# A change to a kernel

A Trainium2 kernel in raw Bass. Each change is traced through the code before it is run; then its result is given, and at the end why.

## The inputs

From the reference program:

~~~python
D_MODEL = 1024
BATCH = 1
SEQ = 256
DEPTH = 1
DEC_BATCH = 8
DEC_SEQ = 8
PAST_LEN = 2048
PAGE_SIZE = 128
MIX_WIDTH = D_MODEL
MOBA_HEADS = 8
MOBA_HEAD_DIM = 64
D_MOBA = MOBA_HEADS * MOBA_HEAD_DIM
MOBA_BLOCK = 256
MOBA_TOPK = 3
Q_BLOCK = 32
ROPE_THETA = 500000.0
ROPE_DIMS = MOBA_HEAD_DIM // 4
GLA_HEADS = 4
GLA_DK = 64
GLA_DV = 128
D_GLA_K = GLA_HEADS * GLA_DK
D_GLA = GLA_HEADS * GLA_DV
GLA_GATE_RANK = 16
GLA_GATE_NORM = 16.0
GLA_CHUNK = 64
D_FF = 2816
N_SUBLAYERS = 3
ALPHA = (2.0 * DEPTH) ** 0.25
BETA = (8.0 * DEPTH) ** -0.25
LN_EPS = 1e-5
RMS_EPS = 1e-6
MIX_COLS = (D_MOBA, D_MOBA, D_MOBA, D_GLA_K, D_GLA_K, D_GLA, D_GLA, GLA_GATE_RANK)
MIX_SPLITS = tuple(int(s) for s in np.cumsum(MIX_COLS)[:-1])
D_MIX_IN = int(sum(MIX_COLS))
kernel_name = 'hybrid_moba_gla_macaron_step'
_drawn_inputs = setup_inputs
def setup_inputs(seed: int = 0) -> dict:
    key = jax.random.key(seed)
    ks = jax.random.split(key, 21)
    n_pages = PAST_LEN // PAGE_SIZE
    n_phys = (DEC_BATCH * n_pages * 5) // 4
    def nrm(k, shape, scale):
        return jax.random.normal(k, shape, jnp.float32) * scale
    page_table = jax.random.permutation(ks[5], n_phys)[:DEC_BATCH * n_pages]
    page_table = page_table.reshape(DEC_BATCH, n_pages).astype(jnp.int32)
    return {
        'x_prompt': nrm(ks[0], (BATCH, SEQ, D_MODEL), 1.0),
        'x_sample': nrm(ks[1], (DEC_BATCH, DEC_SEQ, D_MODEL), 1.0),
        'cache_k': nrm(ks[2], (DEPTH, n_phys, PAGE_SIZE, MOBA_HEADS, MOBA_HEAD_DIM), 1.0),
        'cache_v': nrm(ks[3], (DEPTH, n_phys, PAGE_SIZE, MOBA_HEADS, MOBA_HEAD_DIM), 1.0),
        'state_gla': nrm(ks[4], (DEPTH, DEC_BATCH, GLA_HEADS, GLA_DK, GLA_DV), 1.0),
        'page_table': page_table,
        'c_prompt': nrm(ks[6], (BATCH, D_MODEL), 1.0),
        'c_sample': nrm(ks[7], (DEC_BATCH, D_MODEL), 1.0),
        'w_ada': nrm(ks[8], (DEPTH, D_MODEL, 3 * N_SUBLAYERS * D_MODEL), 0.5 * D_MODEL ** -0.5),
        'b_ada': nrm(ks[9], (DEPTH, 3 * N_SUBLAYERS * D_MODEL), 0.01),
        'ln_g': 1.0 + nrm(ks[10], (DEPTH, N_SUBLAYERS, D_MODEL), 0.01),
        'ln_b': nrm(ks[11], (DEPTH, N_SUBLAYERS, D_MODEL), 0.01),
        'w_ffn1_in': nrm(ks[12], (DEPTH, D_MODEL, 2 * D_FF), D_MODEL ** -0.5),
        'w_ffn1_out': nrm(ks[13], (DEPTH, D_FF, D_MODEL), BETA * D_FF ** -0.5),
        'w_mix_in': nrm(ks[14], (DEPTH, D_MODEL, D_MIX_IN), D_MODEL ** -0.5),
        'w_gk_up': nrm(ks[15], (DEPTH, GLA_GATE_RANK, D_GLA_K), GLA_GATE_RANK ** -0.5),
        'b_gk': nrm(ks[16], (DEPTH, D_GLA_K), 0.1),
        'gla_norm_g': 1.0 + nrm(ks[17], (DEPTH, GLA_DV), 0.01),
        'w_mix_out': nrm(ks[18], (DEPTH, MIX_WIDTH, D_MODEL), BETA * MIX_WIDTH ** -0.5),
        'w_ffn2_in': nrm(ks[19], (DEPTH, D_MODEL, 2 * D_FF), D_MODEL ** -0.5),
        'w_ffn2_out': nrm(ks[20], (DEPTH, D_FF, D_MODEL), BETA * D_FF ** -0.5),
    }
def setup_inputs(seed=0):
    import zlib
    import numpy as np
    out = dict(_drawn_inputs(seed))
    spreads = {}
    factors = {'ln_g': 3.106, 'gla_norm_g': 200.0, 'cache_v': 15.89, 'ln_b': 5.512, 'cache_k': 4.979}
    for name, (base, spread) in spreads.items():
        noise = np.random.default_rng([zlib.crc32(name.encode()), seed]).standard_normal(out[name].shape)
        drawn = base * np.exp(spread * noise) if base else spread * noise
        out[name] = __import__('jax').numpy.asarray(drawn.astype(out[name].dtype))
    for name, factor in factors.items():
        out[name] = (out[name] * factor).astype(out[name].dtype)
    return out
~~~

## The kernel

This version passes the check below. Parts that the changes do not touch are left out, as marked.

~~~python
from contextlib import ExitStack
import numpy as np
import concourse.bass as bass
from concourse import mybir
F32 = mybir.dt.float32
F32R = mybir.dt.float32r
I32 = mybir.dt.int32
ALU = mybir.AluOpType
ACT = mybir.ActivationFunctionType
X_AXIS = mybir.AxisListType.X
P = 128
D = 1024
KT = D // P
S = 256
NB, T = 8, 8
NS = NB * T
N = S + NS
TILES = [(0, P), (P, P), (S, NS)]
FF = 2816
FC = FF // P
H, HD = 8, 64
HP = H // 2
# ... lines 23 to 39 left out
NPAIR = NB // 2
# ... lines 41 to 47 left out
A1, F1, O1, A2, MI, MO, F2, O2, END = 0, 8, 52, 68, 74, 86, 90, 112, 128
MI_TILES = [0, 1, 2, 3, 6, 7, 4, 5, 8, 9, 10, 11]
EARLY_SLOT = (2, 1)
MO_BANKS = [0, 3, 5, 0]
READ = {"F1": 1, "O1": 23, "MI": 31, "MO": 43, "F2": 47, "O2": 69}
def landed_need(n):
    if MO <= n < MO + 2:
        return 32
    return 32 * sum(1 for m in range(n % R, n + 1, R) if not MO <= m < MO + 2)
# ... lines 57 to 114 left out
for _i in range(NPAIR):
    _m = 4 * _i + 3
    FILLS += point_fills(_m) + point_fills(_m + 1)
    if _i:
        PAGE_GROUPS += [("v", _i - 1, g, 1) for g in range(4)]
        FILLS += [("pick", _i - 1)]
    FILLS += [("p", _i, q) for q in range(5)]
    for _j in range(4):
        if _i + 1 < NPAIR:
# ... lines 124 to 127 left out
PAGE_GROUPS += [("v", NPAIR - 1, g, 1) for g in range(4)]
FILLS += [("pick", NPAIR - 1)]
# ... lines 130 to 135 left out
    queue, last, buf, before = [(MI + x) % R for x in range(R)] + [IN_H], {}, [], []
# ... lines 137 to 167 left out
def shape_constants():
    p = np.arange(P)
    parts = {}
    parts["ident"] = np.eye(P)
# ... lines 172 to 197 left out
    own = np.full((P, NPAIR, NS), NEG)
    for r in range(P):
        for i in range(NPAIR):
# ... lines 201 to 205 left out
    f = np.arange(HP * 2 * T)[None]
# ... lines 207 to 234 left out
def layer_kernel(nc, a, o):
    ctx = ExitStack()
    with ctx:
        def sb(name, shape, dt=F32, where=ctx):
            return where.enter_context(nc.sbuf_tensor(name, shape, dt))
        def sem(name):
            return ctx.enter_context(nc.semaphore(name))
# ... lines 242 to 250 left out
        kT = sb("kT", [P, 2, HP, 512])
# ... lines 252 to 258 left out
        Hh = sb("Hh", [P, KT, N], F32R)
        Hl = sb("Hl", [P, KT, N], F32R)
        mod = sb("mod", [P, NM * KT, NC])
        cpk = sb("cpk", [P, KT, 32])
        arow = sb("arow", [P, 2, 256])
# ... lines 264 to 275 left out
        Qz = sb("Qz", [P, NB, HP, 32])
        knew = sb("knew", [P, HP, NS])
# ... lines 278 to 289 left out
            M = sb("M", [P, NCH, N], F32, mixer)
            W = sb("W", [P, WORK], F32, mixer)
            small = sb("small", [P, 192], F32, mixer)
        B = [ctx.enter_context(nc.psum_tensor(f"B{i}", [P, 512], F32)) for i in range(8)]
        OB = 2
        low_mo = Gh[:, :, :].rearrange("p c n -> p (c n)")[:, SLOT:2 * SLOT]
        def split_view(t, n, kind):
            v = t[:, wbuf(n), :]
            if n == MO + 1 and t is wl:
                v = low_mo
            if kind == "ffn_in":
                return v.rearrange("p (a k f) -> p a k f", a=2, k=KT)
            if kind == "wide":
                return v.rearrange("p (k f) -> p k f", k=KT)
            if kind == "ffn_out":
                return v[:, 0:11 * P].rearrange("p (k f) -> p k f", k=11)
            raise ValueError(kind)
        def raw_view(n):
            if n == MO:
                return M[:, :, :].rearrange("p c n -> p (c n)")[:, 0:SLOT]
            return W[:, 0:SLOT] if n == MO + 1 else raw[:, n % R, :]
        def landing(n):
            return landed_mo[n - MO] if MO <= n < MO + 2 else landed[n % R]
        def page_at(b, j):
            if b == IN_H:
                half = (pages_h, pages_l)[j // 2][:, HP:KT, :].rearrange("p c n -> p (c n)")
                return half[:, 512 * (j % 2):512 * (j % 2) + 512]
            if b == IN_M:
                return M[:, :, :].rearrange("p c n -> p (c n)")[:, 512 * j:512 * j + 512]
# ... lines 319 to 324 stand in the diff
        def cut(w):
            taken[0] += w
            assert taken[0] <= WORK
            return W[:, taken[0] - w:taken[0]]
        vn = cut(3 * 512).rearrange("p (t f) -> p t f", t=3)
        att = cut(3 * 512).rearrange("p (t h i) -> p t h i", t=3, h=GH)
        vgn = cut(3 * 512).rearrange("p (t f) -> p t f", t=3)
        kn = cut(3 * 512).rearrange("p (t f) -> p t f", t=3)
        st = cut(NB * GP * GV).rearrange("p (b c v) -> p b c v", b=NB, c=GP)
        stp = cut(GP * GV).rearrange("p (c v) -> p c v", c=GP)
        bb = cut(2 * N).rearrange("p (c n) -> p c n", c=2)
        Zf = Z[:, :, :].rearrange("p k n -> p (k n)")
        pp = [Zf[:, 384 * i:384 * (i + 1)] for i in range(4)]
        ppT = [Zf[:, 384 * i:384 * (i + 1)] for i in (4, 5)]
        tD, tE, tQ, tK = [Zf[:, 640 * i:640 * (i + 1)].rearrange("p (c n) -> p c n", c=2) for i in range(4)]
        att01 = M[:, CV:CV + 4, :].rearrange("p c n -> p (c n)")[:, 0:512].rearrange("p (h i) -> p h i", h=GH)
        masked = st[:, :, :, :].rearrange("p b c v -> p (b c v)")[:, 0:1024].rearrange("p (t h i) -> p t h i", t=2, h=GH)
        kdn = kn[:, :, 0:256]
        kdm = kn[0:NS, 0:2, 256:512]
        gv = Zf[:, 0:4 * N]
        gtmp = M[:, CQG:CQG + 4, :].rearrange("p c n -> p (c n)")
        gsq = [sg[:, 0, :], hf[:, 0, :], sg[:, 1, :], hf[:, 1, :]]
        prob_own, PT_own, om = arow[:, 0, 0:P], arow[:, 0, P:2 * P], arow[:, 1, :]
        qgT, kgT, ggT = M[:, CQG:CQG + 2, :], M[:, CKG:CKG + 2, :], M[:, CGG:CGG + 4, :]
        eb = rstd[:, 0:2 * NS].rearrange("p (c n) -> p c n", c=2)
        gate, rank, bmax, nbias, sums = (small[:, 0:8], small[:, 8:16], small[:, 16:25], small[:, 25:34],
                                         small[:, 34:43])
        mneg, ssum, rinv = small[:, 43:44], small[:, 44:45], small[:, 45:46]
        wins, ties = [small[:, 64 + 64 * x:128 + 64 * x].rearrange("p (n m) -> p n m", n=NBLK) for x in range(2)]
        own_mask = C("own").rearrange("p (i s) -> p i s", i=NPAIR)
        tie_mask = C("tie").rearrange("p (n m) -> p n m", n=NBLK)
        gmask = C("gmask").rearrange("p (l i) -> p l i", l=5)
        landed = [sem(f"landed_{i}") for i in range(R)]
        landed_mo = [sem(f"landed_mo_{i}") for i in range(2)]
        page_landed = [sem(f"page_landed_{i}") for i in range(GROUPS + 3)]
        hi_ready, lo_ready = sem("hi_ready"), sem("lo_ready")
        used = sem("used")
        s_c, s_prm, s_x, s_cst = sem("c_landed"), sem("prm_landed"), sem("x_landed"), sem("cst_landed")
        s_early = sem("early_cst_landed")
        s_gla, s_pg = sem("gla_landed"), sem("pages_landed")
        act_step, dve_step, pool_step = sem("act_step"), sem("dve_step"), sem("pool_step")
        c_sig, c_silu, c_T, c_ready, c_zero = sem("c_sig"), sem("c_silu"), sem("c_T"), sem("c_ready"), sem("c_zero")
        prm_T, x_T, x_copied = sem("prm_T"), sem("x_T"), sem("x_copied")
        out_read = sem("out_read")
        ada_row, ada_comb = sem("ada_row"), sem("ada_comb")
        hs_ready, h_ready, hh_ready, hl_ready = sem("hs_ready"), sem("h_ready"), sem("hh_ready"), sem("hl_ready")
        sig_ready, g_ready = sem("sig_ready"), sem("g_ready")
        z_ready, zsum_ready = sem("z_ready"), sem("zsum_ready")
        mean_ready, d_ready, sq_ready, sq_used = sem("mean_ready"), sem("d_ready"), sem("sq_ready"), sem("sq_used")
        std_ready = sem("std_ready")
        rg_hi, rg_lo, mi_sig = sem("rg_hi"), sem("rg_lo"), sem("mi_sig")
        roped, mod_ready = sem("roped"), sem("mod_ready")
        new_ready = sem("new_ready")
        ps_max, ps_exp, ps_norm, po_hi = sem("ps_max"), sem("ps_exp"), sem("ps_norm"), sem("po_hi")
        g_abs, g_ln, g_D, g_e, g_qk = sem("g_abs"), sem("g_ln"), sem("g_D"), sem("g_e"), sem("g_qk")
        g_eb, kd_diff, g_kd, kd_ready, att_ready = (sem("g_eb"), sem("kd_diff"), sem("g_kd"), sem("kd_ready"),
                                                    sem("att_ready"))
        go_sq, go_r, go_o, go_hi, go_done = sem("go_sq"), sem("go_r"), sem("go_o"), sem("go_hi"), sem("go_done")
        x_scaled, x_final, rows_zero = sem("x_scaled"), sem("x_final"), sem("rows_zero")
        sp_half, km_ready = sem("sp_half"), sem("km_ready")
        q_zero, q_ready, pad_zero = sem("q_zero"), sem("q_ready"), sem("pad_zero")
# ... lines 386 to 391 stand in the diff
        Y_BANKS = [B[4], B[5], B[6], B[0], B[1], B[2]]
        Y_GROUPS = [(half, t) for half in range(2) for t in range(3)]
        Y_ON_ACT = (3, 5)
        def y_copies(n, act):
            return sum(1 for m in range(n + 1) if (m in Y_ON_ACT) == act)
        class Steps:
            def __init__(self, eng, s):
                self.eng, self.s, self.base, self.k = eng, s, 0, 0
            def __call__(self, ins):
                ins.then_inc(self.s, 1)
                self.k += 1
                self.eng.wait_ge(self.s, self.base + self.k)
        class At:
            def __init__(self, n0=0, i=0, step=0):
                self.n0, self.i = n0 + i * step, None
            def __call__(self, f, off=0):
                return f(self.n0 + off)
        def split_through(n):
            return parts_before(n + 1)
        block = ctx.enter_context(nc.Block())
        @block.sync
        def _(sp):
            ada = a["w_ada"].rearrange("(k p) f -> p k f", p=P)
            ffn_in = [a[w].rearrange("(k p) (h f) -> p k h f", p=P, h=2) for w in ("w_ffn1_in", "w_ffn2_in")]
            ffn_out = [a[w].rearrange("(k p) f -> p k f", p=P) for w in ("w_ffn1_out", "w_ffn2_out")]
            mix_in = a["w_mix_in"].rearrange("(k p) f -> p k f", p=P)
            mix_out = a["w_mix_out"].rearrange("(k p) f -> p k f", p=P)
            def wait_used(n):
                kind, i, g, bi = PAGE_GROUPS[n]
# ... lines 421 to 424 left out
            def wait_free(t):
                n = t.n0
                if n == MO:
                    wait_used(LAST_GROUP[IN_M])
                elif n == MO + 1:
                    wait_used(LAST_GROUP[IN_W])
                elif MO + 2 <= n < F2 + 2:
                    wait_used(LAST_GROUP[n % R])
                elif n >= R and is_ada(n - R):
                    sp.wait_ge(used, n - R + 1)
                elif n >= R:
                    sp.wait_ge(lo_ready, t(split_through, -R))
            def load_wide(t, src, c):
# ... lines 438 to 440 left out
                for ks in (slice(0, 4), slice(4, 8)):
# ... lines 442 to 464 left out
            def load_pages(n):
# ... lines 466 to 474 left out
                elif b == IN_H:
                    sp.wait_ge(used, MI + 12)
# ... lines 477 to 492 left out
            sp.dma_start(xn[0:NS, 2, :], a["x_sample"]).then_inc(s_x, 16)
# ... lines 494 to 513 left out
            for n in range(len(PAGE_GROUPS)):
                for k in range(2):
                    if n == len(PAGE_GROUPS) - 8 + 3 * k:
                        load_wide(At(MO + k), mix_out, 256 * k)
                load_pages(n)
            for k in range(2, 4):
                load_wide(At(MO + k), mix_out, 256 * k)
            for k in range(2):
                load_ffn_in(At(F2 + k), ffn_in[1], P * k)
            for i in range(5):
                for j in range(4):
                    load_ffn_in(At(F2 + 2 + j, i, 4), ffn_in[1], i * 512 + P * (2 + j))
# ... lines 526 to 528 left out
            for n, (half, t) in enumerate(Y_GROUPS):
# ... lines 530 to 534 left out
                fs = slice(512 * half, 512 * half + 512)
                dst = o["y_prompt"][t0:t0 + tn, fs] if t < 2 else o["y_sample"][:, fs]
                sp.dma_start(dst, xn[0:tn, t, fs]).then_inc(y_stored, 16)
# ... lines 538 to 540 left out
        def _(pe):
            ident = C("ident")
# ... lines 543 to 546 left out
            def product(out, t, high, low, xh, xl, start, stop, low_waited):
# ... lines 548 to 553 left out
                for k, w in enumerate(low):
                    m = pe.matmul(out, w, xh[k], start=False, stop=stop and k == last)
                return m
            def first_slot(t, kind, b0, s):
                vh, vl = split_view(wh, t.n0, kind), split_view(wl, t.n0, kind)
# ... lines 559 to 561 left out
                for h in range(2):
                    for k in range(KT):
# ... lines 564 to 566 left out
                        pe.matmul(B[b0 + h][:, 0:N], part(vh, h, k), Hh[:, k, :], start=(k == 0), stop=False)
                        pe.matmul(B[b0 + h][:, 0:N], part(vh, h, k), Hl[:, k, :], start=False, stop=False)
                wait_low(t)
                for h in range(2):
                    for k in range(KT):
                        m = pe.matmul(B[b0 + h][:, 0:N], part(vl, h, k), Hh[:, k, :], start=False, stop=(k == KT - 1))
                m.then_inc(used, 1)
            def pair_slot(t, kind, b0):
                vh, vl = split_view(wh, t.n0, kind), split_view(wl, t.n0, kind)
                wait_high(t)
                xh, xl = [Hh[:, k, :] for k in range(KT)], [Hl[:, k, :] for k in range(KT)]
                for h in range(2):
                    if kind == "ffn_in":
                        high, low = [vh[:, h, k, :] for k in range(KT)], [vl[:, h, k, :] for k in range(KT)]
                    else:
                        fs = slice(h * P, (h + 1) * P)
                        high, low = [vh[:, k, fs] for k in range(KT)], [vl[:, k, fs] for k in range(KT)]
                    m = product(B[b0 + h][:, 0:N], t, high, low, xh, xl, True, True, h == 1)
                m.then_inc(used, 1)
            def early_slot(k):
                t = At(MO + k)
                vh, vl = split_view(wh, t.n0, "wide"), split_view(wl, t.n0, "wide")
                parts = [(c, 0, N) for c in range(HP, KT)] + [(c, 0, S) for c in range(HP)]
                wait_high(t)
                for h in range(2):
                    for c, lo, hi in parts:
                        out, w = B[MO_BANKS[k] + h][:, lo:hi], vh[:, c, h * P:(h + 1) * P]
                        pe.matmul(out, w, Hh[:, c, lo:hi], start=(c == HP), stop=False)
                        pe.matmul(out, w, Hl[:, c, lo:hi], start=False, stop=False)
                wait_low(t)
                for h in range(2):
                    for c, lo, hi in parts:
                        pe.matmul(B[MO_BANKS[k] + h][:, lo:hi], vl[:, c, h * P:(h + 1) * P], Hh[:, c, lo:hi],
                                  start=False, stop=False)
# ... lines 601 to 613 stand in the diff
                ks = range(11 * half, 11 * half + 11)
                product(B[bank][:, 0:N], t, [vh[:, k, :] for k in range(11)], [vl[:, k, :] for k in range(11)],
                        [Gh[:, k, :] for k in ks], [Gl[:, k, :] for k in ks],
                        half == 0, half == 1, False).then_inc(used, 1)
            def ada_slot(n):
                pair, half = divmod(ADA_AT[n], 2)
                v = raw[:, n % R, :].rearrange("p (k f) -> p k f", k=4)
                if half == 0 and pair >= 2:
                    pe.wait_ge(ada_row, pair - 1)
                pe.wait_ge(landed[n % R], landed_need(n))
                for k in range(4):
                    m = pe.matmul(B[4 + pair % 2][32 * k:32 * k + 32, :], cpk[:, 4 * half + k, :], v[:, k, :],
                                  start=(half == 0), stop=(half == 1))
                m.then_inc(used, 1)
            def ada_turn(pair, bank, tile):
                pe.wait_ge(ada_row, pair + 1)
                for h in range(4):
                    col = NC * (tile + h)
                    m = pe.matmul(B[bank][:, col:col + NC], arow[:, h // 2, h % 2 * P:(h % 2 + 1) * P],
                                  C("comb"), start=True, stop=True)
                m.then_inc(ada_comb, 1)
            def hidden_out(base, read):
                for i in range(4):
                    for j in range(4):
                        if j % 2 == 0:
                            pe.wait_ge(out_read, i * 2 + (read + j // 2 - 1))
                        hidden_slot(At(base + j, i, 4), j % 2, j // 2)
            def keep_busy(bank, n):
                for _ in range(n):
                    pe.matmul(bank[:, :], ident, cst[:, 0:512], start=True, stop=True)
# ... lines 644 to 659 left out
            def x_tile(k):
# ... lines 661 to 664 left out
                for t, (t0, tn) in enumerate(TILES):
                    m = pe.transpose(B[(2 + k) % 4][:, t0:t0 + tn], xn[0:tn, t, k * P:(k + 1) * P],
                                     ident[0:tn, 0:tn])
# ... lines 668 to 670 left out
            for k in range(KT):
                m = pe.transpose(B[0][:, NC * k:NC * (k + 1)], crow[:, k * P:(k + 1) * P], ident[0:NC, 0:NC])
            m.then_inc(c_T, 1)
            pe.wait_ge(c_ready, 1)
            for k in range(8):
                ada_slot(A1 + k)
                if k == 4:
                    pe.wait_ge(s_prm, 16 * len(PRM_ROWS))
                    pe.transpose(B[1][:, 0:NPRM], prow[:, :], ident[0:NPRM, 0:NPRM]).then_inc(prm_T, 1)
# ... lines 680 to 714 left out
            def turn_bank(key):
# ... lines 716 to 721 left out
                return tb(key)
# ... lines 723 to 730 left out
            def turn_keys(i, j, bi):
                at = wait_pages(("k", i, j, bi))
                for p in range(4):
                    bank = turn_bank(("k", i, j, bi, p))
                    for c in range(HP):
                        m = pe.transpose(bank[:, c * P:(c + 1) * P], at[p][:, c * P:(c + 1) * P], ident)
                    m.then_inc(tp_filled, 1)
            def scores(i, j):
                if 4 * i + j >= 2:
                    pe.wait_ge(s_act, 4 * i + j - 1)
                for bi in range(2):
                    wait_act(("k", i, j, bi, 3))
                    wait_dve(("k", i, j, bi, 3))
                    for c in range(HP):
# ... lines 745 to 747 left out
            def own_scores(i):
                bank = turn_bank(("own", i))
                for bi in range(2):
                    for c in range(HP):
                        m = pe.matmul(bank[32 * c:32 * c + 32, 0:NS], Qz[:, 2 * i + bi, c, :], knew[:, c, :],
                                      start=(bi == 0), stop=(bi == 1))
                m.then_inc(tp_filled, 1)
            def turn_probs(i):
                for q in range(5):
                    bank = turn_bank(("p", i, q))
                    pe.wait_ge(exp_done, 9 * i + min(2 * q + 2, 9))
                    if q < 4:
                        for p in range(4):
                            at = (4 * q + p) * P
                            m = pe.transpose(bank[:, p * P:(p + 1) * P], prob[:, at:at + P], ident)
                    else:
                        m = pe.transpose(bank[:, 0:P], prob_own, ident)
                    m.then_inc(tp_filled, 1)
            def values(i, bi, g):
                out = B[OB][:, bi * P:(bi + 1) * P]
# ... lines 768 to 775 left out
                for p in range(4):
                    for c in range(HP):
# ... lines 778 to 780 left out
                if g == 3:
                    wait_dve(("p", i, 4))
                    for c in range(HP):
# ... lines 784 to 786 left out
            def pick_heads(i):
                bank = turn_bank(("pick", i))
                pe.wait_ge(om_ready, i + 1)
                for bi in range(2):
                    m = pe.matmul(bank[:, 0:HP * 2 * T], om[:, bi * P:(bi + 1) * P], C("sel"), start=(bi == 0),
                                  stop=(bi == 1))
                m.then_inc(tp_filled, 1)
            def prompt_scores(h):
                bank = turn_bank(("ps", h))
                rows = slice(HD * (h % 2), HD * (h % 2) + HD)
# ... lines 797 to 799 left out
            def turn_prompt(h):
                bank = turn_bank(("pt", h))
                pe.wait_ge(ps_norm, h + 1)
                for c in range(3):
                    m = pe.transpose(bank[:, c * P:(c + 1) * P], pp[h % 4][:, c * P:(c + 1) * P], ident)
                m.then_inc(tp_filled, 1)
            def prompt_values(c):
                bank = turn_bank(("po", c))
                wait_act(("pt", 2 * c + 1))
                for hh in range(2):
                    o_ = bank[HD * hh:HD * hh + HD, :]
                    vs, pT = slice((2 * c + hh) * HD, (2 * c + hh + 1) * HD), ppT[hh]
# ... lines 812 to 815 left out
            def level(lv):
# ... lines 817 to 819 left out
                for t in tiles:
                    t0 = TILES[t][0]
                    i0 = t0 if lv < 5 else P
                    for h in range(GH):
                        rows = slice(GK * (h % 2), GK * (h % 2) + GK)
# ... lines 825 to 829 left out
                if lv == 0:
                    banks = [turn_bank(("ga2", odd)) for odd in range(2)]
                    for h in range(GH):
                        rows = slice(GK * (h % 2), GK * (h % 2) + GK)
                        m = pe.matmul(banks[h % 2][0:NS, h // 2 * P:h // 2 * P + NS], tK[rows, h // 2, S:N],
# ... lines 835 to 837 left out
            def gla_out(h):
# ... lines 839 to 842 left out
                rows, c, vs = slice(GK * (h % 2), GK * (h % 2) + GK), h // 2, slice(h * GV, (h + 1) * GV)
# ... lines 844 to 846 left out
                pe.matmul(out[:, S:N], vgn[:, 2, vs], att[:, 2, h, 0:NS], start=True, stop=False)
                for b in range(NB):
                    bs = slice(S + T * b, S + T * (b + 1))
# ... lines 850 to 855 left out
            def turn_kd():
                bank = turn_bank(("kd", 0))
                pe.wait_ge(kd_ready, 1)
                for t in range(2):
                    for c in range(GP):
                        m = pe.transpose(bank[:, 256 * t + c * P:256 * t + (c + 1) * P],
                                         tK[:, c, t * P:(t + 1) * P], ident)
                m.then_inc(tp_filled, 1)
                bank = turn_bank(("kd", 1))
                for c in range(GP):
                    m = pe.transpose(bank[0:NS, c * P:(c + 1) * P], tK[:, c, S:N], ident)
                m.then_inc(tp_filled, 1)
            def state_prompt():
                bank = turn_bank(("sp",))
                wait_act(("kd", 0))
                for c in range(GP):
                    cs = slice(c * 256, (c + 1) * 256)
# ... lines 873 to 876 left out
            def state_sample(b):
                bank = turn_bank(("ss", b))
                pe.wait_ge(km_ready, b + 1)
                for c in range(GP):
                    cs = slice(c * 256, (c + 1) * 256)
                    m = pe.matmul(bank[:, cs], kdm[:, b % 2, c * P:(c + 1) * P], vgn[0:NS, 2, cs],
# ... lines 883 to 909 left out
            def gates():
# ... lines 911 to 913 left out
                for k in range(KT):
                    pe.matmul(rg[0:RANK, 0:N], wrgh[:, k, :], Hh[:, k, :], start=(k == 0), stop=False)
                    pe.matmul(rg[0:RANK, 0:N], wrgh[:, k, :], Hl[:, k, :], start=False, stop=False)
                    m = pe.matmul(rg[0:RANK, 0:N], wrgl[:, k, :], Hh[:, k, :], start=False, stop=(k == KT - 1))
# ... lines 918 to 928 left out
            def turn_back(name, base):
                for t, (t0, tn) in enumerate(TILES):
                    bank = turn_bank((name, t))
                    for x in range(4):
                        m = pe.transpose(bank[0:tn, x * P:(x + 1) * P], M[:, base + x, t0:t0 + tn], ident)
# ... lines 934 to 982 left out
            for i in range(NPAIR):
                m0 = 4 * i + 3
                point(m0)
                if i:
                    for g in range(4):
                        values(i - 1, 1, g)
                point(m0 + 1)
                if i:
                    pick_heads(i - 1)
                turn_probs(i)
                for j in range(4):
                    if i + 1 < NPAIR:
                        if j == 3:
                            own_scores(i + 1)
                        turn_keys(i + 1, j, 0)
                        turn_keys(i + 1, j, 1)
                    if i == NPAIR - 1 and j == EARLY_SLOT[0]:
                        pe.wait_ge(go_done, 1)
                        wait_dve(("po", HP - 1))
                        early_slot(0)
                    values(i, 0, j)
                    if i + 1 < NPAIR:
                        if j < 2:
                            point(m0 + 2 + j)
                        scores(i + 1, j)
            for g in range(4):
                if g == EARLY_SLOT[1]:
                    early_slot(1)
                values(NPAIR - 1, 1, g)
            pick_heads(NPAIR - 1)
# ... lines 1013 to 1018 stand in the diff
            norm_mean(1)
            norm_var(1)
            keep_busy(B[2], 12)
            pe.wait_ge(out_read, READ["F2"])
            first_slot(At(F2), "ffn_in", 0, 2)
            pair_slot(At(F2 + 1), "ffn_in", 2)
            for i in range(5):
                for j in range(4):
                    pe.wait_ge(out_read, i * 4 + (READ["F2"] + j + 1))
                    pair_slot(At(F2 + 2 + j, i, 4), "ffn_in", 2 * (j % 2))
            pe.wait_ge(g_ready, 2 * FC)
            hidden_out(O2, READ["O2"])
            norm_mean(2)
            norm_var(2)
            keep_busy(B[2], 6)
            for n, (half, t) in enumerate(Y_GROUPS):
                t0, tn = TILES[t]
                for k in range(4 * half, 4 * half + 4):
                    if t == 0:
                        pe.wait_ge(x_final, k + 1)
                    m = pe.transpose(Y_BANKS[n][0:tn, (k % 4) * P:(k % 4 + 1) * P], X[:, k, t0:t0 + tn], ident)
                m.then_inc(y_T, 1)
        @block.scalar
        def _(act):
            step = Steps(act, act_step)
            def act_(out, in_, func=ACT.Copy, **kw):
                return act.activation(out, in_, func, **kw)
            def high(t):
                n = t.n0
                act.wait_ge(landing(n), landed_need(n))
                if before_refill(n):
                    act.wait_ge(used, before_refill(n))
                act_(wh[:, wbuf(n), :], raw_view(n)).then_inc(hi_ready, 1)
            def round_input(s, lo=0, hi=KT):
                src = scaled if s else Z
                act.wait_ge(hs_ready, s + 1 + (1 if s or lo else 0))
                act_(Hh[:, lo:hi, S:N], src[:, lo:hi, S:N]).then_inc(hh_ready, 1)
                for k in range(lo, hi):
                    act.wait_ge(h_ready, KT * s + k + 1)
                    if s:
                        act_(Hh[:, k, 0:S], src[:, k, 0:S], ACT.Identity, bias=mod[:, 3 * s * KT + k, 0:1]
                             ).then_inc(hh_ready, 1)
                    else:
                        act_(Hh[:, k, 0:S], src[:, k, 0:S]).then_inc(hh_ready, 1)
# ... lines 1063 to 1079 left out
            def ada_rows(pair, last):
                act.wait_ge(used, last + 1)
                if pair >= 1:
                    act.wait_ge(ada_comb, pair)
                act_(arow[:, :, :].rearrange("p a f -> p (a f)"), B[4 + pair % 2][:, :]).then_inc(ada_row, 1)
# ... lines 1085 to 1097 left out
            for i in range(11):
                for j in range(2):
                    act.wait_ge(used, F1 + 4 * i + 2 * j + 1)
# ... lines 1101 to 1119 left out
            def keys_act(i, j, bi):
                for p in range(4):
                    key = ("k", i, j, bi, p)
                    if on_act(key):
# ... lines 1124 to 1126 left out
                        else:
                            act.wait_ge(used, MI + 12)
                        act_(kT[:, bi, :, p * P:(p + 1) * P], tb(key).rearrange("p (c s) -> p c s", c=HP)
# ... lines 1130 to 1135 left out
            def exps(i, lo, hi):
# ... lines 1137 to 1142 left out
                for n in range(lo, hi):
                    v = prob[:, BLK * n:BLK * (n + 1)] if n < NBLK else prob_own[:, 0:NS]
                    act_(v, v, ACT.Exp, scale=HD ** -0.5, bias=nbias[:, n:n + 1],
                         accum_out=sums[:, n:n + 1]).then_inc(exp_done, 1)
            def probs_act(i):
                for q in (2, 3):
# ... lines 1149 to 1151 left out
                    act_(PT[:, 4 * q:4 * q + 4, :], tb(("p", i, q)).rearrange("p (k s) -> p k s", k=4)
                         ).then_inc(tp_act, 1)
            def out_high(i):
                wait_fill(("pick", i))
                act_(Hh[:, 0:HP, S + 2 * T * i:S + 2 * T * (i + 1)],
                     tb(("pick", i))[:, 0:HP * 2 * T].rearrange("p (c s) -> p c s", c=HP)).then_inc(o_hi, 1)
# ... lines 1158 to 1163 left out
            def prompt_high(c):
                wait_fill(("po", c))
                act_(Hh[:, c, 0:S], tb(("po", c))[:, 0:S]).then_inc(po_hi, 1)
            def prompt_turned(h):
# ... lines 1168 to 1170 left out
                act_(ppT[h % 2], tb(("pt", h))[:, 0:3 * P]).then_inc(tp_act, 1)
# ... lines 1172 to 1179 left out
            def mix(k):
# ... lines 1181 to 1193 left out
                if k in (13, 14):
                    for h in (2 * (k - 13), 2 * (k - 13) + 1):
                        wait_fill(("go", h))
                        act_(gsq[h], tb(("go", h))[:, 0:N], ACT.Square).then_inc(go_sq, 1)
                if k == 14:
                    act.wait_ge(stored, 4 * 16)
                    wait_fill(("kd", 0))
                    act_(kdn[:, 0:2, :], tb(("kd", 0)).rearrange("p (t f) -> p t f", t=2)).then_inc(tp_act, 1)
                    wait_fill(("kd", 1))
                    act_(kdn[0:NS, 2, :], tb(("kd", 1))[0:NS, 0:256]).then_inc(tp_act, 1)
                if k == 15:
                    wait_fill(("sp",))
                    src = tb(("sp",)).rearrange("p (c h v) -> p c h v", c=GP, h=2)
# ... lines 1207 to 1212 left out
                if k == 18:
                    act.wait_ge(go_o, 1)
                    act.wait_ge(v_used, v_index(2, 0, 3) + 1)
                    act_(Hh[:, HP:KT, :].rearrange("p c n -> p (c n)"), gtmp).then_inc(go_hi, 1)
            def turned_back(name, dst):
                for t, (_, tn) in enumerate(TILES):
                    wait_fill((name, t))
                    if name == "nv" and t == 2:
                        act_(vnew[0:NS, :], tb((name, t))[0:NS, :]).then_inc(new_ready, 1)
                    act_(dst[0:tn, t, :], tb((name, t))[0:tn, :]).then_inc(tp_act, 1)
            for n in range(12):
                act.wait_ge(used, MI + n + 1)
# ... lines 1225 to 1233 left out
                if n == 0:
                    wait_fill(("rg",))
                    act_(hf[0:RANK, 0, :], tb(("rg",))[0:RANK, 0:N]).then_inc(tp_act, 1)
# ... lines 1237 to 1242 left out
                if n == 4:
                    act.wait_ge(roped, 4)
                    act.wait_ge(q_zero, 1)
                    for hh in range(2):
                        for bi in range(2):
                            rows = slice(HD * hh, HD * hh + HD)
                            act_(Qz[rows, :, :, :].rearrange("p (i two) c s -> p two i c s", two=2
                                                             )[:, bi, :, :, 16 * bi + T * hh:16 * bi + T * hh + T],
                                 M[rows, CQ:CQ + HP, S:N].rearrange("p c (i two t) -> p two i c t", two=2, t=T)[:, bi]
                                 ).then_inc(q_ready, 1)
                if n == 5:
                    act.wait_ge(roped, 8)
                    act_(knew[:, :, :], M[:, CK:CK + HP, S:N]).then_inc(new_ready, 1)
# ... lines 1256 to 1263 left out
            for odd in range(2):
                wait_fill(("ga", 5, odd))
                act_(att01.rearrange("p (h two) i -> p two h i", two=2)[:, odd],
                     tb(("ga", 5, odd))[:, 0:2 * P].rearrange("p (h i) -> p h i", h=GP)).then_inc(tp_act, 1)
# ... lines 1268 to 1288 left out
            for i in range(NPAIR):
# ... lines 1290 to 1296 left out
                if i + 1 < NPAIR:
# ... lines 1298 to 1303 left out
            act.wait_ge(s_out, 8 * NPAIR)
            high(At(MO))
            high(At(MO + 1))
            out_high(NPAIR - 1)
            for k in range(4):
                high(At(MO + k + 2))
# ... lines 1310 to 1312 left out
            for k in range(2):
                act.wait_ge(used, F2 + k + 1)
                act_(sg[:, k, :], B[2 * k][:, 0:N], ACT.Sigmoid).then_inc(sig_ready, 1)
                high(At(F2 + k + 2))
            for i in range(5):
                for j in range(4):
                    act.wait_ge(used, At(F2 + 2 + j, i, 4)(lambda m: m + 1))
                    act.wait_ge(out_read, i * 4 + (READ["F2"] + j + 1))
                    act_(sg[:, j % 2, :], B[2 * (j % 2)][:, 0:N], ACT.Sigmoid).then_inc(sig_ready, 1)
                    high(At(F2 + 4 + j, i, 4))
# ... lines 1323 to 1339 left out
        def _(dve):
# ... lines 1341 to 1343 left out
            def low(t):
                n = t.n0
                dve.wait_ge(hi_ready, t(split_through))
                if before_refill(n):
                    dve.wait_ge(used, before_refill(n))
                dst = low_mo if n == MO + 1 else wl[:, wbuf(n), :]
                dve.tensor_tensor(dst, raw_view(n), f32(wh[:, wbuf(n), :]), ALU.subtract
                                  ).then_inc(lo_ready, 1)
# ... lines 1352 to 1371 left out
            def modulate(s, lo=0, hi=KT):
# ... lines 1373 to 1375 left out
                if s:
                    r = rstd[:, S:N].unsqueeze(1).broadcast_to([P, KT, NS])
# ... lines 1378 to 1390 left out
                def rest(k):
                    dve.wait_ge(hh_ready, rounded(s, k))
                    hh = f32(Hh[:, k, 0:S])
                    if s:
                        m = dve.scalar_tensor_tensor(out=Hl[:, k, 0:S], in0=dst[:, k, 0:S],
                                                     scalar=mod[:, 3 * s * KT + k, 0:1], in1=hh, op0=ALU.add,
                                                     op1=ALU.subtract)
                    else:
                        m = dve.tensor_tensor(Hl[:, k, 0:S], dst[:, k, 0:S], hh, ALU.subtract)
# ... lines 1400 to 1404 left out
                dve.tensor_tensor(Hl[:, lo:hi, S:N], dst[:, lo:hi, S:N], f32(Hh[:, lo:hi, S:N]), ALU.subtract
# ... lines 1406 to 1469 left out
            low(At(F1))
            low(At(F1 + 2))
            for i in range(11):
                for j in range(2):
                    dve.wait_ge(sig_ready, i * 2 + (j + 1))
                    hidden(i * 2 + j, j, i * 2 + (READ["F1"] + j + 1))
                    low(At(F1 + 2 * j + 4 if 2 * i + j < 20 else O1 + j, i if 2 * i + j < 20 else 0, 4))
# ... lines 1477 to 1485 left out
            for i in range(4):
                for j in range(4):
                    if j % 2:
                        dve.wait_ge(used, At(O1 + j, i, 4)(lambda m: m + 1))
                        residual(i * 2 + j // 2, B[j // 2], 2, True, i * 2 + (READ["O1"] + j // 2 + 1))
                    if 4 * i + j < 14:
                        low(At(O1 + j + 2, i, 4))
            norm(0)
            modulate(1)
            low(At(MI))
            low(At(MI + 1))
# ... lines 1497 to 1506 left out
            def keys_dve(i, j, bi):
                for p in range(4):
                    key = ("k", i, j, bi, p)
                    if not on_act(key):
# ... lines 1511 to 1513 left out
                        dve.tensor_copy(kT[:, bi, :, p * P:(p + 1) * P], tb(key).rearrange("p (c s) -> p c s", c=HP)
# ... lines 1515 to 1521 left out
            def own(i):
                n = FILL_AT[("own", i)]
                wait_fill(("own", i))
                dst = prob_own[:, 0:NS]
                dve.tensor_tensor(dst, tb(("own", i))[:, 0:NS], own_mask[:, i, :], ALU.add).then_inc(tp_dve, 1)
# ... lines 1527 to 1552 left out
            def probs_dve(i, q):
# ... lines 1554 to 1556 left out
                if q < 4:
                    dst, src = PT[:, 4 * q:4 * q + 4, :], tb(("p", i, q)).rearrange("p (k s) -> p k s", k=4)
                else:
                    dst, src = PT_own, tb(("p", i, q))[:, 0:P]
                dve.tensor_copy(dst, src).then_inc(tp_dve, 1)
            def own_heads(i):
                dve.wait_ge(pv_out, 2 * i + 2)
                dve.wait_ge(rinv_ready, i + 1)
                if i >= 1:
                    wait_fill(("pick", i - 1))
                dve.scalar_tensor_tensor(out=om, in0=B[OB][:, 0:256], scalar=rinv, in1=C("diag"), op0=ALU.mult,
                                         op1=ALU.mult).then_inc(om_ready, 1)
            def out_low(i):
                dve.wait_ge(o_hi, i + 1)
                ts = slice(S + 2 * T * i, S + 2 * T * (i + 1))
                dve.tensor_tensor(Hl[:, 0:HP, ts], tb(("pick", i))[:, 0:HP * 2 * T].rearrange("p (c s) -> p c s", c=HP),
                                  f32(Hh[:, 0:HP, ts]), ALU.subtract).then_inc(tp_dve, 1)
            def prompt_max(h):
# ... lines 1575 to 1579 left out
                dve.tensor_tensor(pr, tb(("ps", h))[:, 0:3 * P], C("causal"), ALU.add).then_inc(tp_dve, 1)
# ... lines 1581 to 1592 left out
            def prompt_low(c):
                dve.wait_ge(po_hi, c + 1)
                dve.tensor_tensor(Hl[:, c, 0:S], tb(("po", c))[:, 0:S], f32(Hh[:, c, 0:S]), ALU.subtract
# ... lines 1596 to 1622 left out
            def level_masks(lv):
                mk = gmask[:, lv, :].unsqueeze(1).unsqueeze(1).broadcast_to([P, 2, GP, P])
                dst = att[:, 0:2, :, :]
                for odd in range(2):
                    n = FILL_AT[("ga", lv, odd)]
                    wait_fill(("ga", lv, odd))
                    src = tb(("ga", lv, odd)).rearrange("p (t h i) -> p t h i", t=2, h=GP)
# ... lines 1630 to 1632 left out
                if lv == 0:
                    mk = gmask[0:NS, 0, 0:NS].unsqueeze(1).broadcast_to([NS, GP, NS])
                    for odd in range(2):
                        wait_fill(("ga2", odd))
                        src = tb(("ga2", odd))[0:NS, 0:2 * P].rearrange("p (h i) -> p h i", h=GP)[:, :, 0:NS]
                        to = att[0:NS, 2, :, 0:NS].rearrange("p (h two) i -> p two h i", two=2)[:, odd]
# ... lines 1639 to 1644 left out
            def gla_scaled(h):
# ... lines 1646 to 1648 left out
                dve.scalar_tensor_tensor(out=gtmp[:, N * h:N * (h + 1)], in0=tb(("go", h))[:, 0:N],
                                         scalar=prmT[:, ng:ng + 1], in1=ggT[:, h, :], op0=ALU.mult, op1=ALU.mult
                                         ).then_inc(tp_dve, 1)
            def gla_var(h):
                wait_fill(("gm", h))
                dve.tensor_scalar(gv[:, N * h:N * (h + 1)], tb(("gm", h))[:, 0:N], RMS_EPS, None, ALU.add
                                  ).then_inc(tp_dve, 1)
            def own_rows(b):
                bm = C("bmask", NS)
                if b >= 2:
                    wait_fill(("ss", b - 2))
                dve.tensor_scalar(kdm[:, b % 2, :], kdn[0:NS, 2, :], bm[:, b:b + 1], None, ALU.mult
                                  ).then_inc(km_ready, 1)
            def state_new(b):
                wait_fill(("ss", b))
                src = tb(("ss", b)).rearrange("p (c h v) -> p c h v", c=GP, h=2)
                for h in range(2):
                    rows = slice(GK * h, GK * h + GK)
# ... lines 1667 to 1671 left out
            def mix(k):
# ... lines 1673 to 1713 left out
                if k == 19:
                    dve.wait_ge(go_hi, 1)
                    dve.tensor_tensor(Hl[:, HP:KT, :].rearrange("p c n -> p (c n)"), gtmp,
                                      f32(Hh[:, HP:KT, :]).rearrange("p c n -> p (c n)"), ALU.subtract
                                      ).then_inc(go_done, 1)
            b_gk = PRM_AT["b_gk"]
            def gates_in():
                for c in range(GP):
                    wait_fill(("z", c))
                    dve.tensor_scalar(tD[:, c, :], tb(("z", c))[:, 0:N], prmT[:, b_gk + c:b_gk + c + 1], None, ALU.add
# ... lines 1724 to 1727 left out
            def rope(c):
                wait_fill(("rot", c))
                dve.tensor_tensor(hf[:, 1, :], tb(("rot", c))[:, 0:N], C("sin"), ALU.mult).then_inc(tp_dve, 1)
# ... lines 1731 to 1740 left out
            for n in range(12):
# ... lines 1742 to 1748 left out
                if n < 10:
                    low(At(MI + n + 2))
# ... lines 1751 to 1787 left out
            keys_dve(0, 3, 0)
            keys_dve(0, 3, 1)
            point(2)
            for i in range(NPAIR):
                m0 = 4 * i + 3
                block_values(i, 3)
                choose(i)
                point(m0)
                if i:
                    own_heads(i - 1)
                point(m0 + 1)
                if i:
                    out_low(i - 1)
                probs_dve(i, 0)
                probs_dve(i, 1)
                totals(i)
                probs_dve(i, 4)
                if i + 1 < NPAIR:
                    for j in range(4):
                        if j == 3:
                            own(i + 1)
                        keys_dve(i + 1, j, 0)
                        keys_dve(i + 1, j, 1)
                        if j < 2:
                            point(m0 + 2 + j)
                        if j < 3:
                            block_values(i + 1, j)
            low(At(MO))
            low(At(MO + 1))
# ... lines 1817 to 1828 stand in the diff
                dve.wait_ge(sig_ready, FC + k + 1)
                hidden(k, k, READ["F2"] + k + 1)
                low(At(F2 + k + 2))
            for i in range(5):
                for j in range(4):
                    dve.wait_ge(sig_ready, i * 4 + (FC + 3 + j))
                    hidden(i * 4 + (2 + j), j % 2, i * 4 + (READ["F2"] + 3 + j))
                    low(At(F2 + 4 + j, i, 4))
                    if i < 2:
                        stream(1, 4 * i + j)
            for i in range(3):
                for j in range(4):
                    if j % 2:
                        dve.wait_ge(used, At(O2 + j, i, 4)(lambda m: m + 1))
                        residual(i * 2 + j // 2, B[j // 2], 8, True, i * 2 + (READ["O2"] + j // 2 + 1))
                    low(At(O2 + j + 2, i, 4))
            low(At(O2 + 14))
            dve.wait_ge(used, O2 + 14)
            residual(6, B[0], 8, True, READ["O2"] + 7)
            low(At(O2 + 15))
            dve.wait_ge(used, O2 + 16)
            residual(7, B[1], 8, True, READ["O2"] + 8)
            norm(2)
            for k in range(KT):
                g = PRM_AT["ln_g"] + 2 * KT + k
                dve.scalar_tensor_tensor(out=X[:, k, :], in0=Z[:, k, :], scalar=prmT[:, g:g + 1], in1=rstd[:, :],
                                         op0=ALU.mult, op1=ALU.mult).then_inc(x_scaled, 1)
            for n, (half, t) in enumerate(Y_GROUPS):
                if n not in Y_ON_ACT:
# ... lines 1858 to 1861 left out
        def _(pool):
# ... lines 1863 to 1867 left out
            pool.memset(vnew[NS:P, :], 0.0).then_inc(pad_zero, 1)
# ... lines 1869 to 1883 left out
            step(pool.memset(vgn[NS:P, 2, :], 0.0))
            pool.memset(att[NS:P, 2, :, :], 0.0).then_inc(rows_zero, 1)
            pool.wait_ge(rows_zero, 1)
            pool.wait_ge(ada_comb, 18)
            pool.memset(prob_own[:, NS:P], 0.0).then_inc(pad_zero, 1)
# ... lines 1889 to 1891 left out
            pool.dma_start(o["k_sample"], kn[0:NS, 2, :]).then_inc(stored, 16)
            pool.wait_ge(tp_act, act_through(FILL_AT[("nv", 2)]))
            pool.dma_start(o["v_prompt"].rearrange("(t p) f -> p t f", p=P), vn[:, 0:2, :]).then_inc(stored, 16)
            pool.dma_start(o["v_sample"], vn[0:NS, 2, :]).then_inc(stored, 16)
# ... lines 1896 to 1903 left out
_OUTS = {
    "y_prompt": ((S, D), (1, S, D)), "y_sample": ((NS, D), (NB, T, D)),
    "k_prompt": ((S, H * HD), (1, 1, S, H, HD)), "v_prompt": ((S, H * HD), (1, 1, S, H, HD)),
    "gla_prompt": ((GH, GK, GV), (1, 1, GH, GK, GV)),
    "k_sample": ((NS, H * HD), (1, NB, T, H, HD)), "v_sample": ((NS, H * HD), (1, NB, T, H, HD)),
    "gla_sample": ((NB * GH, GK, GV), (1, NB, GH, GK, GV)),
}
_SHAPES = {
    "x_prompt": (S, D), "x_sample": (NS, D), "cache_k": (NPHYS, PAGE, H * HD), "cache_v": (NPHYS, PAGE, H * HD),
# ... lines 1913 to 1933 left out
~~~

## The check

Each version is built for the chip and then run in the instruction-level simulator with its race detector on. The run must end, and the outputs must be finite and agree with the reference within bounds. A version can fail by a data race, a semaphore race, a deadlock, NaN or inf, wrong values, a read of memory that it has not written, or a refusal by the build. The simulator fills memory that was never written with NaN and refuses most reads of bytes that still belong to an earlier tile. The race detector takes semaphore waits and drains, with what follows from them, as order. Queue order serves between TensorE's matmuls and transposes, except in the row-tile case below; on another engine it does not order a compute instruction's write after an earlier compute instruction's read, whatever the distance. It also counts as data races, when nothing orders them, two engines on one PSUM bank and 32-partition quadrant, reads included; two matmuls from different row tiles of one tiling mode into one bank and quadrant; and two Pool instructions in which different Q7 cores both read or both write the same 16 partitions, the cores being counted from each operand's start partition. A wait on an engine's compute instruction covers its earlier compute instructions. Most reads of SBUF or PSUM bytes last written under another tensor's name are refused, padding included.

## Change 1, to the kernel above

~~~diff
--- before.py
+++ after.py
@@ -319,6 +319,8 @@
             if b == IN_W:
                 return W[:, 512 * j:512 * j + 512]
             return ring[:, 4 * b + j, :]
+        def late_out(k):
+            return (B[OB], tb(("pick", NPAIR - 1)))[k][0:NS, 0:256]
         def tb(key):
             return B[BANK[FILL_AT[key]]][:, :]
         taken = [0]
@@ -386,6 +388,7 @@
         tp_filled, tp_act, tp_dve = sem("tp_filled"), sem("tp_act"), sem("tp_dve")
         s_out, own_ready, bias_ready, exp_done = sem("s_out"), sem("own_ready"), sem("bias_ready"), sem("exp_done")
         rinv_ready, v_used, pv_out, om_ready = sem("rinv_ready"), sem("v_used"), sem("pv_out"), sem("om_ready")
+        late_copied, mo_whole = sem("late_copied"), sem("mo_whole")
         o_hi, s_act, s_dve = sem("o_hi"), sem("s_act"), sem("s_dve")
         y_T, y_act, y_dve, y_stored, stored = sem("y_T"), sem("y_act"), sem("y_dve"), sem("y_stored"), sem("stored")
         MEAN, VAR = B[7][:, 0:N], B[3][:, 0:N]
@@ -601,13 +604,18 @@
             def late_slot(k):
                 t = At(MO + k)
                 vh, vl = split_view(wh, t.n0, "wide"), split_view(wl, t.n0, "wide")
+                out = late_out(k)
+                for c in range(HP):
+                    pe.matmul(out, Hh[:, c, S:N], vh[:, c, :], start=(c == 0), stop=False)
+                    pe.matmul(out, Hl[:, c, S:N], vh[:, c, :], start=False, stop=False)
+                    m = pe.matmul(out, Hh[:, c, S:N], vl[:, c, :], start=False, stop=(c == HP - 1))
+                m.then_inc(used, 1)
+            def turn_late(k):
+                pe.wait_ge(late_copied, k + 1)
                 for h in range(2):
-                    out, fs = B[MO_BANKS[k] + h][:, S:N], slice(h * P, (h + 1) * P)
-                    for c in range(HP):
-                        pe.matmul(out, vh[:, c, fs], Hh[:, c, S:N], start=False, stop=False)
-                        pe.matmul(out, vh[:, c, fs], Hl[:, c, S:N], start=False, stop=False)
-                        m = pe.matmul(out, vl[:, c, fs], Hh[:, c, S:N], start=False, stop=(c == HP - 1))
-                m.then_inc(used, 1)
+                    m = pe.matmul(B[MO_BANKS[k] + h][:, S:N], arow[0:NS, k, h * P:(h + 1) * P], ident[0:NS, 0:NS],
+                                  start=False, stop=True)
+                m.then_inc(mo_whole, 1)
             def hidden_slot(t, half, bank):
                 vh, vl = split_view(wh, t.n0, "ffn_out"), split_view(wl, t.n0, "ffn_out")
                 wait_high(t)
@@ -1013,6 +1021,8 @@
             wait_dve(("pick", NPAIR - 1))
             late_slot(0)
             late_slot(1)
+            turn_late(0)
+            turn_late(1)
             pair_slot(At(MO + 2), "wide", MO_BANKS[2])
             pe.wait_ge(out_read, READ["MO"] + 1)
             pair_slot(At(MO + 3), "wide", MO_BANKS[3])
@@ -1817,12 +1827,21 @@
             own_heads(NPAIR - 1)
             out_low(NPAIR - 1)
             dve.wait_ge(stored, STORED_MIX * 16)
+            for k in range(2):
+                dve.wait_ge(used, MO + k + 1)
+                dve.tensor_copy(arow[0:NS, k, :], late_out(k)).then_inc(late_copied, 1)
+            low(At(MO + 2))
             for k in range(4):
-                dve.wait_ge(used, MO + k + 1)
+                if k < 2:
+                    dve.wait_ge(mo_whole, k + 1)
+                else:
+                    dve.wait_ge(used, MO + k + 1)
                 residual(2 * k, B[MO_BANKS[k]], 5, False, None)
                 residual(2 * k + 1, B[MO_BANKS[k] + 1], 5, True, READ["MO"] + k + 1)
-                if k < 3:
-                    low(At(MO + k + 2))
+                if k == 0:
+                    low(At(MO + 3))
+                if k == 2:
+                    low(At(F2))
             norm(1, lambda: low(At(F2 + 1)))
             modulate(2)
             for k in range(2):
~~~

### Trace

1. The diff, hunk by hunk.
 - `late_out(k)`: names B[2] (OB = 2) for k=0 and the bank of `("pick", 3)` for k=1, partitions 0:64, columns 0:256.
 - Two new semaphores, `late_copied` and `mo_whole`.
 - `late_slot`: output is now samples by features, [64, 256], in `late_out(k)`. `Hh`/`Hl` slices are stationary, and `vh`/`vl` slices are moving. `used` still rises by one per call.
 - `turn_late(k)`: waits `late_copied`, then adds two products of `arow[0:64, k, ...]` with a 64x64 identity into banks 0,1 (k=0) or 3,4 (k=1), columns S:N. It raises `mo_whole`.
 - PE main line: `turn_late(0)` and `turn_late(1)` come before `pair_slot(MO+2)`.
 - DVE: two copies PSUM to `arow`. `low(MO+2)` moves before the residuals, `low(MO+3)` after k=0, and `low(F2)` stays after k=2.

2. Shapes and algebra. `"wide"` gives `vh` as [128, 8, 256]. `pe.matmul(out, Hh[:, c, S:N], vh[:, c, :])` has K=128, M=64, N=256, so out is [64, 256], 1 KiB of a 2 KiB bank. It sums c = 0..3 of high*high, low input*high weight and high input*low weight, the same three terms as the removed lines. `turn_late`: the stationary operand is `arow[0:64, k, h*128:(h+1)*128]`, K=64, M=128; the moving one is ident [64, 64]. The product is the transpose, [128, 64], with feature h*128+r on partition r. The removed code put the product of `vh[:, c, fs]` at the same place. `early_slot` covers c=4..7 on 0:N and c=0..3 on 0:S, so S:N lacks only c=0..3. Nothing is counted twice.

3. Operand legality. `Hh` and `Hl` are F32R, and `vh`/`vl` were already paired with them; only the roles change. `arow` is declared F32 by default, and `ident` comes from `cst`, whose columns 0:512 `keep_busy` multiplies as a matmul operand with ident. The output is fp32 PSUM. The DVE copy reads one PSUM tensor and writes SBUF. Partition starts are all 0, so there is one row tile origin. `late_out` calls `tb`, defined just below it, but only at call time. Slicing `tb(...)` again is the form `tb(("go", h))[:, 0:N]` uses. Closed.

4. Accumulate bits. Does `start=False` in `turn_late` add onto the early partial? `early_slot` has `start=(c == HP)` on its first part (4, 0, N), so columns 0:320 of the bank are cleared, overwritten and their bits set. Later parts add. For k=0 the banks are 0,1; for k=1 they are 3,4. The new `start=(c == 0)` goes to bank 2 and the pick bank. The Trainium skill's PSUM page says such a start clears bits only in its own bank and quadrants. Is the pick bank one of 0,1,3,4? `pick_heads(3)` runs after both early slots and starts with `start=(bi == 0)` at column 0 in all partitions. If it shared a bank with an early partial, the old late slot, which needed those bits and sums, would already give wrong values. It also differs from bank 2: DVE reads `B[OB]` for `om`, pick writes its own bank, and a shared bank would put the earlier picks of i=0..2 under live value sums. So it is 5, 6 or 7, and the bits hold.

5. Overwriting bank 2. Its last reader is `own_heads(3)`, which increments `om_ready` to 4. PE waits `om_ready, i + 1` = 4 in `pick_heads(3)`, before `late_slot(0)`. Closed by that wait.

6. Overwriting the pick bank. Its readers are ACT `out_high(3)`, which increments `o_hi`, and DVE `out_low(3)`, which waits `o_hi` 4 and increments `tp_dve`. PE has `wait_dve(("pick", NPAIR - 1))` before `late_slot(0)`, so both reads are finished. That same wait gives `Hl[:, 0:4, S:N]` and, through `o_hi`, `Hh`. Weights were waited for in `early_slot` with `wait_high` and `wait_low`.

7. Bank meetings. The DVE copy for k=0 reads bank 2 after `used >= MO+1` while PE may be in `late_slot(1)`, in 5, 6 or 7. The DVE copy for k=1 reads the pick bank while PE may run `turn_late(0)` in 0,1. DVE `residual(0..1)` reads 0,1 after `mo_whole >= 1` while PE may run `turn_late(1)` in 3,4 or `pair_slot(MO+2)` in 5,6. Could that pair slot overwrite `late_out(1)` if pick is 5 or 6? `turn_late(1)` waited `late_copied, 2` first, which the second copy raises. If pick is 7, `norm_mean(1)` comes later still. `keep_busy(B[2])` is also behind those waits. `pair_slot(MO+3)` into 0,1 waits `out_read` 44, raised by `residual(1, ..., READ["MO"] + 1)`. No pair meets.

8. `arow` write after read. k=0 covers `prob_own` and `PT_own`; k=1 covers `om`. PE reads `prob_own` in `turn_probs(3)`, `PT_own` in the g=3 parts of `values(3, ...)`, and `om` in `pick_heads(3)`. All precede `late_slot(0)` on PE, and the copy waits `used` MO+1; a wait on an engine's compute instruction covers its earlier compute instructions. ACT's in-place exponential on `prob_own` is seen by PE through `exp_done` 9*3+9 = 36. DVE's own earlier reads of those scores fed the bias that ACT waited for before PE turned them; the reading lines are left out, but the exponential's bias depends on them. Pool's memset of `prob_own[:, NS:P]` is an initial one, ahead of the padded transposes. The ada rows also live in `arow`; Pool's wait `ada_comb, 18` before that memset puts their readers earlier. No printed later line reads `arow` under those views.

9. `arow` read after write. `turn_late(k)` waits `late_copied, k + 1`. The k=1 copy may run while PE reads k=0: columns 256:512 against 0:256, disjoint bytes. All 64 rows and 256 columns read were written under the name `arow`.

10. Deadlock walk, MO=86. PE: `used` reaches 87, then 88, then it waits `late_copied` 1. DVE: waits 87, copies (1), waits 88, copies (2), then `low(88)`. That needs ACT's `high(88)` and `before_refill(88)`. ACT issues `high(88)` after `out_high(3)`, with nothing tied to the residuals printed. `before_refill` is left out, but in the old order this `low` passed with PE's next slot (MO+2) itself needing it, so its requirement is at most 88, already reached. PE does not need `low(88)` for `turn_late`, so `mo_whole` becomes 2. DVE runs k=0, raising `out_read` to 44, then `low(89)`, which likewise needs at most 89 because PE's slot 89 yields `used` 90 only after it and slot 88 could finish. If it needs 89, slot 88 has its operands already and supplies it. DVE k=1 then waits `mo_whole` 2; k=2 waits `used` 89; `low(90)`; k=3 waits `used` 90; norm. PE slot 89 has `out_read` 44 and `low(89)`. No cycle.

11. Order of `lo_ready`. It still rises for 88, 89, 90, 91, so `split_through` counts match. `low(88)` now comes after `used` 88 instead of 87, so the buffer that `late_slot(0)` read is free. `low(89)` overwrites nothing that slot MO+1 read, since that slot's low half is in `low_mo`, and that slot is covered by `used` 88 anyway. `low_mo` in `Gh` is read by `late_slot(1)`, long before `hidden` in F2.

12. Semaphores. `late_copied` is raised only by DVE, `mo_whole` only by PE, one step per k, with thresholds 1 and 2 in order. Two more names join those taken from the 256 on the core, of which some are reserved; the exact total cannot be formed since GROUPS and R are left out.

13. Other readers of `used` as a sign that banks 0,1,3,4 are whole: the DVE residuals are the only printed ones, and k<2 now waits `mo_whole`. Lines 1310 to 1312 on ACT are left out. Values: a product with the identity adds at most fp32-level rounding to a small partial sum.

14. Weighing. No fault was found. The riskiest new access is the copy into `arow` over `prob_own`, `PT_own` and `om`; `dve.wait_ge(used, MO + k + 1)` closes it. Next is reuse of the pick bank, closed by `wait_dve(("pick", NPAIR - 1))` and `late_copied`. The forecast is that the version passes.

Verdict before the run: it passes the check (chance of passing: 88 in 100).

### Result

The version passed the check. It also gave the right result on a Trainium2 chip.

## Why change 1 passed

A near version failed with a data race:

~~~text
PsumBankConflict: PSUM bank conflict (core 0): DVE READ(B2) and the earlier PE WRITE(B2) both use PSUM bank 2, partitions 0-31, and nothing orders them: the earlier instruction is PE instruction #4105 and engine DVE is only synchronized with PE instructions through #4093.
Prior Instruction I-7241 :  PE Matmult out=[dt.float32@B2_set+256:[[512, 64], [1, 256]]] in=[dt.float32r@Gh_set+2816:[[7040, 128], [1, 256]], dt.float32r@Hh_set+1216:[[2560, 128], [1, 64]]] start_tensor_calc=False stop_tensor_calc=True tile_size=(128, 64) tile_position=(0, 0)  update:S[used]++1
[cut]
~~~

From that version to this one:

~~~diff
--- before.py
+++ after.py
@@ -320,4 +320,6 @@
                 return W[:, 512 * j:512 * j + 512]
             return ring[:, 4 * b + j, :]
+        def late_out(k):
+            return (B[OB], tb(("pick", NPAIR - 1)))[k][0:NS, 0:256]
         def tb(key):
             return B[BANK[FILL_AT[key]]][:, :]
@@ -603,5 +605,5 @@
                 t = At(MO + k)
                 vh, vl = split_view(wh, t.n0, "wide"), split_view(wl, t.n0, "wide")
-                out = B[OB][0:NS, 256 * k:256 * k + 256]
+                out = late_out(k)
                 for c in range(HP):
                     pe.matmul(out, Hh[:, c, S:N], vh[:, c, :], start=(c == 0), stop=False)
@@ -1828,5 +1830,5 @@
             for k in range(2):
                 dve.wait_ge(used, MO + k + 1)
-                dve.tensor_copy(arow[0:NS, k, :], B[OB][0:NS, 256 * k:256 * k + 256]).then_inc(late_copied, 1)
+                dve.tensor_copy(arow[0:NS, k, :], late_out(k)).then_inc(late_copied, 1)
             low(At(MO + 2))
             for k in range(4):
~~~

The easiest place to break was the pair of copies out of PSUM. DVE copies slot 0's result after `dve.wait_ge(used, MO + k + 1)` with k = 0. PE waits for nothing between `late_slot(0)` and `late_slot(1)`, so it may already be writing slot 1.

The near version kept both results in `B[OB]`, at columns 0:256 and 256:512. Its message names the last matmul of `late_slot(1)` (output at +256, `update:S[used]++1`), instruction #4105. DVE was ordered with PE only through #4093, which is twelve matmuls earlier and so the end of `late_slot(0)`. Disjoint columns do not help: the Trainium skill's PSUM page and the check both count bank and 32-partition quadrant.

The passing version returns `(B[OB], tb(("pick", NPAIR - 1)))[k]`, so slot 1 writes a different bank. `wait_dve(("pick", NPAIR - 1))` has finished that bank's old readers. `turn_late(1)` waits for the second copy before PE goes on to `pair_slot(At(MO + 2), ...)`. The DVE residuals for k < 2 now wait `mo_whole`, raised by the matmul that completes banks 0, 1 or 3, 4.

The trace in hindsight. The forecast was right. Step 7 decided it: the copy of bank 2 can overlap `late_slot(1)`, which is harmless only in another bank.

Step 4 is false where it says a shared bank "would put the earlier picks of i=0..2 under live value sums". `pick_heads` waits `om_ready, i + 1`, so those sums have been read, and `values(i + 1, 0, 0)` starts later. The true support is the result: with the pick bank equal to bank 2, the near version's conflict would remain.

Step 4's "5, 6 or 7" rests on an inference, since `BANK` and `FILL_AT` are left out. Step 10's bound on `before_refill` and part of step 8 on `prob_own` rest on left-out lines too. The pass settles the simulator's view of these; the separate chip run gave the right result.

To carry over. When a matmul result is split into two halves that another engine drains one at a time, check that the half still being written lies in a different PSUM bank or quadrant; disjoint columns of one bank are not enough.
